# A change to a kernel

A Trainium2 kernel in Tile for eight cores. Each change is traced through the code before it is run; then its result is given, and at the end why.

## The inputs

From the reference program:

~~~python
D_MODEL = 1024
BATCH = 1
SEQ = 256
DEPTH = 2
POOL_WINDOWS = (2, 4, 8, 16)
POOL_GROUPS = len(POOL_WINDOWS)
POOL_GROUP_DIM = D_MODEL // POOL_GROUPS
POOL_WIDTH = POOL_GROUPS * POOL_GROUP_DIM
ATTN_GROUPS = ((128, 1), (512, 4), (2048, 16))
HEADS_PER_GROUP = 4
N_HEADS = HEADS_PER_GROUP * len(ATTN_GROUPS)
HEAD_DIM = D_MODEL // 8
ATTN_WIDTH = N_HEADS * HEAD_DIM
ATTN_OUT = HEADS_PER_GROUP * HEAD_DIM
Q_BLOCK = 64
NEG_INF = -1e30
N_BUCKETS = 32
MAX_DISTANCE = 1024
D_FF = ((8 * D_MODEL // 3 + 255) // 256) * 256
CONV_WIDTH = 3
EPS = 1e-6
SPLITS = [int(s) for s in np.cumsum([POOL_WIDTH, ATTN_WIDTH, ATTN_WIDTH, ATTN_WIDTH, D_MODEL])]
IN_WIDTH = POOL_WIDTH + 3 * ATTN_WIDTH + 2 * D_MODEL
kernel_name = "hybrid_pool_dilated_attn_convffn_encoder"
_drawn_inputs = setup_float32
def setup_float32(seed: int = 0) -> dict:
    key = jax.random.key(0)
    ks = jax.random.split(key, 16)
    f32 = jnp.float32
    def nrm(k, shape, scale):
        return jax.random.normal(k, shape, f32) * scale
    return {
        "x": nrm(ks[0], (BATCH, SEQ, D_MODEL), 1.0),
        "w_in": nrm(ks[1], (DEPTH, D_MODEL, IN_WIDTH), D_MODEL ** -0.5),
        "w_pool": nrm(ks[2], (DEPTH, POOL_GROUPS, POOL_GROUP_DIM, POOL_GROUP_DIM), POOL_GROUP_DIM ** -0.5),
        "pool_scale": 1.0 + nrm(ks[3], (DEPTH, POOL_WIDTH), 0.02),
        "w_a": nrm(ks[4], (DEPTH, POOL_WIDTH, D_MODEL), POOL_WIDTH ** -0.5),
        "w_b": nrm(ks[5], (DEPTH, ATTN_OUT, D_MODEL), ATTN_OUT ** -0.5),
        "w_o": nrm(ks[6], (DEPTH, D_MODEL, D_MODEL), D_MODEL ** -0.5),
        "norm1": 1.0 + nrm(ks[7], (DEPTH, D_MODEL), 0.02),
        "norm2": 1.0 + nrm(ks[8], (DEPTH, D_MODEL), 0.02),
        "w_up": nrm(ks[9], (DEPTH, D_MODEL, 2 * D_FF), D_MODEL ** -0.5),
        "conv_w": nrm(ks[10], (DEPTH, CONV_WIDTH, D_FF), CONV_WIDTH ** -0.5),
        "conv_b": nrm(ks[11], (DEPTH, D_FF), 0.01),
        "w_down": nrm(ks[12], (DEPTH, D_FF, D_MODEL), D_FF ** -0.5),
        "rel_bias": nrm(ks[13], (N_BUCKETS, N_HEADS), 0.2),
        "norm_f": 1.0 + nrm(ks[14], (D_MODEL,), 0.02),
    }
def setup_float32(seed=0):
    import zlib
    import numpy as np
    out = dict(_drawn_inputs(seed))
    spreads = {}
    factors = {'pool_scale': 4.464,
     'norm1': 3.899,
     'norm2': 2.82,
     'conv_b': 8.0,
     'rel_bias': 3.55,
     'norm_f': 2.887}
    for name, (base, spread) in spreads.items():
        noise = np.random.default_rng([zlib.crc32(name.encode()), seed]).standard_normal(out[name].shape)
        drawn = base * np.exp(spread * noise) if base else spread * noise
        out[name] = __import__('jax').numpy.asarray(drawn.astype(out[name].dtype))
    for name, factor in factors.items():
        out[name] = (out[name] * factor).astype(out[name].dtype)
    return out
def setup_inputs():
    return {k: jnp.asarray(v).astype(jnp.bfloat16) for k, v in setup_float32(0).items()}
~~~

## The kernel

This version passes the check below. Lines that stand in the diff are not repeated here, as marked.

~~~python
import numpy as np
import ml_dtypes
import concourse.bass as bass
from concourse import mybir
from concourse import replica_groups as rg
A = mybir.ActivationFunctionType
OP = mybir.AluOpType
AX = mybir.AxisListType
BF = mybir.dt.bfloat16
F32 = mybir.dt.float32
GROUPS = [list(range(8))]
P = 128
S = 256
D = 1024
DFF = 2816
FC = DFF // 8
FT = [(0, 128), (128, 128), (256, 96)]
NEG = -1.0e30
EPS = 1e-6
ALL8 = ("core_a", "core_b", "hbm")
WINDOWS = (2, 4, 8, 16)
def input_shard_spec():
    return {
        "w_pool": (None, ("core_a", "core_b"), None, "hbm"),
        "pool_scale": (None, ALL8),
        "w_a": (None, None, ALL8),
        "w_b": (None, None, ALL8),
        "w_o": (None, ALL8, None),
        "w_down": (None, ALL8, None),
        "conv_w": (None, None, ALL8),
        "conv_b": (None, ALL8),
    }
def _buckets(rel):
    n = -rel
    half = 16
    ret = (n < 0).astype(np.int32) * half
    n = np.abs(n)
    max_exact = 8
    large = max_exact + (np.log(np.maximum(n, 1) / max_exact)
                         / np.log(1024 / max_exact) * (half - max_exact)).astype(np.int32)
    large = np.minimum(large, half - 1)
    return (ret + np.where(n < max_exact, n, large)).astype(np.int32)
def _onehot():
    out = np.zeros((2, 33, 4, 256), np.float32)
    x = np.arange(255) - 127
    for p in range(2):
        ds = [2 * x - p, 2 * x + 1 - p, 2 * x, 2 * x]
        ok = [np.abs(ds[0]) <= 64, np.abs(ds[1]) <= 64, ds[2] % 4 == 0, ds[3] % 16 == 0]
        for b in range(4):
            bk = np.where(ok[b], _buckets(ds[b]), 32)
            out[p, bk, b, np.arange(255)] = 1.0
            out[p, 32, b, 255] = 1.0
    return out.astype(ml_dtypes.bfloat16)
def _pool_mats():
    perm = np.concatenate([np.arange(0, S, 2), np.arange(1, S, 2)])
    out = np.zeros((4, S, S), np.float32)
    i = np.arange(S)
    for g, w in enumerate(WINDOWS):
        lo = np.clip(i - w // 2, 0, S)
        hi = np.clip(i - w // 2 + w, 0, S)
        t = np.zeros((S, S), np.float32)
        for r in range(S):
            t[lo[r]:hi[r], r] = 1.0 / (hi[r] - lo[r])
            t[r, r] -= 1.0
        out[g] = t[perm][:, perm]
    return out.astype(ml_dtypes.bfloat16)
def kernel(tc, ins, outs):
# ... lines 68 to 75 stand in the diff
        tc.sbuf_pool(name="wt", bufs=1) as wp,
        tc.sbuf_pool(name="sb", bufs=1) as sb,
        tc.sbuf_pool(name="tmp", bufs=2) as tmp,
        tc.sbuf_pool(name="xb", bufs=2) as xb,
        tc.psum_pool(name="ps", bufs=8) as pp,
        tc.tile_pool(name="dr", bufs=1, space=bass.MemoryType.DRAM) as drp,
    ):
        def ps(dt=F32, n=512):
            return pp.tile([P, n], dt, name="ps", tag="ps")
        gates = {}
        def gate_on(ins, key):
            if key and key in gates:
# ... lines 88 to 113 stand in the diff
        WI = [wp.tile([P, 8, 8 * P], BF, name=f"wi{l}", tag=f"wi{l}") for l in range(2)]
        CT0, CT1, CT2, CW, CV0, CGP, CGA = [i * P for i in (0, 1, 2, 3, 5, 6, 7)]
        WPO = [wp.tile([P, 2, P], BF, name=f"wpo{l}") for l in range(2)]
        WA = [wp.tile([P, 8, P], BF, name=f"wa{l}") for l in range(2)]
        WB = [wp.tile([P, 4, P], BF, name=f"wb{l}") for l in range(2)]
        WO = [wp.tile([P, D], BF, name=f"wo{l}") for l in range(2)]
        WU = [wp.tile([P, 8, 2, FC], BF, name=f"wu{l}") for l in range(2)]
        WD = [wp.tile([P, 3, D], BF, name=f"wd{l}") for l in range(2)]
        tmat = wp.tile([P, 2, S], BF, name="tmat")
        chain = []
        def load(out_, in_, gate=None):
            ins_ = nc.sync.dma_start(out=out_, in_=in_)
            if gate:
                gate_on(ins_, gate)
            if len(chain) >= 3:
                tc.add_manual_dep(ins_.ins, chain[-3], mybir.DependencyInfo(mybir.DependencyClass.Sync, mybir.DependencyReason.DATA), reason="three loads in flight")
            chain.append(ins_.ins.name)
# ... lines 131 to 139 stand in the diff
        def load_mid(l, gate=None):
            load(WA[l][:], ins["w_a"][l].rearrange("(k p) f -> p k f", p=P), gate)
            load(WB[l][:], ins["w_b"][l].rearrange("(k p) f -> p k f", p=P), gate)
            load(WO[l][:], ins["w_o"][l], gate)
        def load_up(l, j, gate=None):
            load(WU[l][:, :, j, :], ins["w_up"][l].rearrange("(k p) f -> p k f", p=P)[:, :, bass.ds(spid * FC + j * DFF, FC)], gate)
        def load_down(l, gate=None):
            for i, (o, n) in enumerate(FT):
                load(WD[l][0:n, i, :], ins["w_down"][l, o:o + n, :], gate)
        def window_mid0():
            load_up(0, 1, "mid0")
        def window_up0():
            load_down(0, "up0")
            load_in(1, 0, 4, "up0")
        def window_in1():
            load_in(1, 4, 8, "in1")
            load_pool(1, "in1")
            load_mid(1, "in1")
        def window_up1():
            load_up(1, 1, "up1")
            load_down(1, "up1")
        hooks = {
            "mid0": window_mid0,
            "up0": window_up0,
            "in1": window_in1,
            "mid1": lambda: load_up(1, 0, "mid1"),
            "up1": window_up1,
        }
        def on_gate(key, ins):
# ... lines 169 to 183 stand in the diff
        nc.sync.dma_start(out=cwt[0:6, :], in_=ins["conv_w"][:, :, :].rearrange("l w f -> (l w) f"))
        nc.sync.dma_start(out=cwt[6:8, :], in_=ins["conv_b"][:, :])
        load(xo[:], ins["x"][0].rearrange("(a i two) d -> two a i d", two=2, a=4)[bass.ds(nc.sync.snap(spid // 4), 1), bass.ds(nc.sync.snap(spid % 4), 1), :, :].rearrange("o q i d -> (o q i) d"))
        load_mid(0)
        load_up(0, 0)
        ones = wp.tile([P, P], BF, name="ones")
        nc.vector.memset(ones[:], 1.0)
        one32 = wp.tile([P, 1], F32, name="one32")
        nc.vector.memset(one32[:], 1.0)
        eps = wp.tile([P, 1], F32, name="eps")
        nc.vector.memset(eps[:], EPS)
        scr = wp.tile([P, 1], F32, name="scr")
        def preload(func, after=None):
# ... lines 197 to 211 stand in the diff
        hank = wp.tile([P, 4, P], BF, name="hank")
        base = tvd[:]
        hsrc = bass.AP(tensor=base.tensor, offset=base.offset, ap=[[1, P], [256, 4], [1, P]])
        nc.gpsimd.dma_start(out=hank[:], in_=hsrc)
        cw = wp.tile([P, 3, 8], F32, name="cw")
        h0 = sb.tile([P, 256], F32, name="h0")
        cd = [wp.tile([P, 3, 3, P], BF, name=f"cd{l}") for l in range(2)]
        def conv_diags(l):
            for i, (o, n) in enumerate(FT):
# ... lines 221 to 226 stand in the diff
                nc.vector.tensor_copy(cw[0:n, i, :], pt[0:n, i * 8:(i + 1) * 8])
            pt = ps(BF, 1024)
            for k in range(8):
                nc.tensor.transpose(pt[:, k * 32:(k + 1) * 32], xo[:, k * P:(k + 1) * P], ident[0:32, 0:32])
            nc.vector.tensor_copy(h0[:], pt[:, 0:256])
        xg0 = sb.tile([P, 2, 8, P], BF, name="xg0")
        diag = sb.tile([P, 2, P], F32, name="diag")
        onesf = sb.tile([P, P], F32, name="onesf")
        nc.vector.memset(onesf[:], 1.0)
        ssq = sb.tile([P, 2], F32, name="ssq")
        junk = sb.tile([P, 2, D], BF, name="junk")
        rsc0 = sb.tile([P, 2], F32, name="rsc0")
        rs0 = sb.tile([P, 256], F32, name="rs0")
        preload(A.Sqrt)
# ... lines 241 to 247 stand in the diff
        nc.scalar.activation(rsc0[:], ssq[:], A.Sqrt, scale=1.0 / D, bias=eps[:])
# ... lines 249 to 281 stand in the diff
            sps = ps()
            for i in range(NP):
# ... lines 284 to 297 stand in the diff
            r_ = tmp.tile([P, 32], F32, name="r_")
            rq = tmp.tile([P, 32], F32, name="rq")
            nc.scalar.activation(rq[:], sps[:, 0:32], A.Sqrt, scale=1.0 / D, bias=eps[:])
            nc.vector.reciprocal(r_[:], rq[:])
# ... lines 302 to 309 stand in the diff
            parts = []
            for hb in range(NP):
                part = xb.tile([P, 8, MB, 32], BF, name=f"part{tag}{hb}", tag=f"part{hb}")
                for i in range(MB):
                    if given:
                        pt = given(hb * MB + i)
                    else:
                        pt = ps()[:, 0:256]
                        mms(pt, hb * MB + i)
                    dst = part[:, :, i, :]
                    src = pt.rearrange("p (s t) -> p s t", t=32)
                    if i % 2 == 0:
                        nc.vector.tensor_copy(dst, src)
                    else:
                        nc.scalar.copy(dst, src)
                parts.append(part)
            return parts
        def mixer(l, xc, full, rs, h):
            wi = WI[l]
            par = lambda k: xc[:, bass.ds(tp1, 1), k, :].rearrange("p o t -> p (o t)")
            def proj_T(dst_ps, col):
                for k in range(8):
                    nc.tensor.matmul(dst_ps, wi[:, k, col:col + P], full(k), start=(k == 0), stop=(k == 7))
            comb = tmp.tile([P, 2, 3, 256], BF, name="comb")
# ... lines 334 to 340 stand in the diff
                        mine = t[:, arm.logical % 2]
                        cc.remote_dma(mine, mine, remote_sem=cc.sems[i], pid=pe.peer_pid, routing_id=pe.peer_routing_id, dma_engine_mask=pe.peer_dma_mask)
                    cc.wait_inc(cc.sems[i], 16, acquire=[t[:]])
                qk_scale = float(P) ** -0.25
                pa, pb = ps(), ps()
                proj_T(pa[:, 0:256], CT0)
                if l == 0:
                    spread_rs0()
                proj_T(pa[:, 256:512], CT1)
                proj_T(pb[:, 0:256], CT2)
                t2 = lambda e: comb[:, bass.ds(e, 1), 2, :].rearrange("p o t -> p (o t)")
                for i_ in range(2):
                    nc.vector.scalar_tensor_tensor(comb[:, bass.ds(vp, 1), i_, :].rearrange("p o t -> p (o t)"), pa[:, i_ * 256:(i_ + 1) * 256], qk_scale, rs, OP.mult, OP.mult)
                nc.vector.scalar_tensor_tensor(t2(vp), pb[:, 0:256], qk_scale, rs, OP.mult, OP.mult)
                if l:
                    rsc = tmp.tile([P, 2], F32, name="rsc")
                    prs = ps()
                    for j in range(2):
                        nc.tensor.matmul(prs[:, j:j + 1], rs[0:1, j * P:(j + 1) * P], one32[0:1, :], start=True, stop=True)
                    nc.vector.tensor_copy(rsc[:], prs[:, 0:2])
                else:
                    rsc = rsc0
                rscp = tmp.tile([P, 1], F32, name="rscp")
                nc.vector.tensor_copy(rscp[:], rsc[:, bass.ds(vp, 1)])
                to_peer(comb, 0)
                pu, pv = ps(), ps()
                for j in range(2):
                    for k in range(8):
                        nc.tensor.matmul(pu[:, j * 256:(j + 1) * 256], xc[:, j, k, :], wi[:, k, CW:CW + 256], start=(k == 0), stop=(k == 7))
                for k in range(8):
                    nc.tensor.matmul(pv[:, 0:P], par(k), wi[:, k, CV0:CV0 + P], start=(k == 0), stop=(k == 7))
                for j in range(2):
                    nc.scalar.activation(uvv[:, bass.ds(ap_, 1), 2 * j:2 * j + 2, :].rearrange("p o a t -> p (o a t)"), pu[:, j * 256:(j + 1) * 256],
                                         A.Copy, scale=rsc[:, j:j + 1])
                nc.vector.tensor_scalar(uvv[:, bass.ds(vp, 1), 4, :].rearrange("p o t -> p (o t)"), pv[:, 0:P],
                                        rscp[:], None, OP.mult)
# ... lines 377 to 383 stand in the diff
                nmx = tmp.tile([P, 1], F32, name="nmx")
                nc.vector.reduce_max(nmx[:], lg[:], axis=AX.X, negate=True)
                pr = tmp.tile([P, 512], BF, name="pr")
                ssum = tmp.tile([P, 1], F32, name="ssum")
                nc.scalar.activation(pr[:], lg[:], A.Exp, bias=nmx[:], accum_out=ssum[:])
# ... lines 389 to 395 stand in the diff
                    proj_T(pg[:, 0:256], c)
                    gin = tmp.tile([P, 256], BF, name="tgf")
                    nc.vector.tensor_tensor(gin[:], pg[:, 0:256], rs, OP.mult)
                    nc.scalar.activation(tg[:, i, :], gin[:], A.Tanh, scale=0.5)
                if l:
                    gate(0, CGP)
                pl = tmp.tile([P, 2, 256], BF, name="pl")
                pp_ = ps()
                for ct in range(2):
                    for j in range(2):
                        nc.tensor.matmul(pp_[:, ct * 256:(ct + 1) * 256], uvv[:, 0, 2 * j + ct, :], tmat[:, j, :], start=(j == 0), stop=(j == 1))
                nc.scalar.copy(pl[:], pp_[:].rearrange("p (c t) -> p c t", c=2))
                po2 = ps()
                for ct in range(2):
                    nc.tensor.matmul(po2[:, 0:256], WPO[l][:, ct, :], pl[:, ct, :], start=(ct == 0), stop=(ct == 1))
                pot = tmp.tile([P, 256], BF, name="pot")
                nc.scalar.activation(pot[:], po2[:, 0:256], A.Copy, scale=gv[:, 40 + l:41 + l])
                inc = cc.remote_dma_broadcast_einops(ag_p[:], pot[:], remote_sem=cc.sems[2], repeat="R p f -> S p R f")
                cc.wait_inc(cc.sems[2], inc, acquire=[ag_p[:]])
                pt = ps()
                for b in range(4):
                    nc.tensor.matmul(pt[:, b * P:(b + 1) * P], pr[:, b * P:(b + 1) * P], dg[:], start=True, stop=True)
                pT = tmp.tile([P, 4, P], BF, name="pT")
                nc.vector.tensor_copy(pT[:], pt[:].rearrange("p (b t) -> p b t", b=4))
                po = ps()
                vop = [uvv[:, 0, 4, :], uvv[:, 1, 4, :]] + [
                    uvv[:, 1, 0:4, :].rearrange("p (j c) t -> p j c t", j=2)[:, bass.ds(tp1, 1), c, :].rearrange("p o t -> p (o t)") for c in range(2)]
                for b in range(4):
                    nc.tensor.matmul(po[:, 0:P], vop[b], pT[:, b, :], start=(b == 0), stop=(b == 3))
                at = tmp.tile([P, P], BF, name="at")
                nc.vector.tensor_copy(at[:], po[:, 0:P])
                inc = cc.remote_dma_broadcast_einops(ag_a[:], at[:], remote_sem=cc.sems[3], repeat="R p f -> S p R f")
                cc.wait_inc(cc.sems[3], inc, acquire=[ag_a[:]])
                if not l:
                    gate(0, CGP)
                    late_setup()
# ... lines 432 to 453 stand in the diff
                o, n = FT[i]
                for k in ks:
                    mm = nc.tensor.matmul(dst[0:n, 0:256], WU[l][:, k, j, o:o + n], full(k), start=(k == 0), stop=(k == 7))
                    if k == 0 and i == 0 and j == 0:
                        on_gate(f"up{l}", mm)
            def conv(i):
                o, n = FT[i]
                asb = tmp.tile([P, 258], BF, name="asb")
                nc.gpsimd.memset(asb[:, 0:1], 0.0)
                nc.gpsimd.memset(asb[:, 257:258], 0.0)
                nc.vector.tensor_tensor(asb[0:n, P + 1:257], pa[i][0:n, 0:P], rs[0:n, 0:P], OP.mult)
                nc.vector.tensor_tensor(asb[0:n, 1:P + 1], pa[i][0:n, P:256], rs[0:n, P:256], OP.mult)
                pc = ps()
                for tap in (0, 2, 1):
                    if tap == 1:
                        nc.tensor.matmul(pc[0:n, 0:P], cd[l][0:n, i, 1, 0:n], asb[0:n, P + 1:257], start=False, stop=False)
                        nc.tensor.matmul(pc[0:n, P:256], cd[l][0:n, i, 1, 0:n], asb[0:n, 1:P + 1], start=False, stop=True)
                    else:
                        src = asb[0:n, tap // 2:tap // 2 + 257]
                        src = bass.AP(tensor=src.tensor, offset=src.offset, ap=[list(src.ap[0]), [P + 1, 2], [1, P]])
                        nc.tensor.matmul(pc[0:n, 0:256], cd[l][0:n, i, tap, 0:n], src, start=(tap == 0), stop=False)
                ge = tmp.tile([P, 256], BF, name="ge", bufs=3)
                nc.scalar.activation(ge[0:n, :], pc[0:n, 0:256], A.Gelu_apprx_tanh, bias=cw[0:n, i, 6 + l:7 + l])
                ges[i] = ge
            def gate(i):
                o, n = FT[i]
                pgr = tmp.tile([P, 256], BF, name="pgr")
                nc.vector.tensor_tensor(pgr[0:n, :], pg[i][0:n, 0:256], rs[0:n, :], OP.mult)
# ... lines 482 to 510 stand in the diff
        for i in range(NP):
            for j in range(2):
                src = xr[i][:, 4 * j:4 * j + 4, :].rearrange("p r (m t) -> p m r t", t=32)
                dst = xc[:, j, MB * i:MB * i + MB, :].rearrange("p m (r t) -> p m r t", t=32)
                cp = nc.vector.tensor_copy(dst, src)
                if i == NP - 1 and j == 0:
                    on_gate("in1", cp)
        h, full, xr, rs = mixer(1, xc, full, rs, h)
        xs, r_ = ffn(1, full, rs, h)
        xn = sb.tile([P, 8, 32], BF, name="xn")
# ... lines 521 to 527 stand in the diff
        fin = wp.tile([P, 8, 8 * P], BF, name="fin", tag="wi0")[0:32]
        with tc.collective(replica_groups=GROUPS, shared_outs=[fin], sems=1) as cc:
            inc = cc.remote_dma_broadcast_einops(fin, on[:], remote_sem=cc.sems[0], repeat="R p f -> S p R f")
            cc.wait_inc(cc.sems[0], inc, acquire=[fin])
        ov = out[0].rearrange("(a i two) d -> two a i d", two=2, a=4)
        for two in range(2):
            eng = nc.sync if two == 0 else nc.scalar
            eng.dma_start(out=ov[two].rearrange("a i d -> i a d"), in_=fin[:, 4 * two:4 * two + 4, :])
~~~

## The check

Each version is built for the chip and then run in the instruction-level simulator with its race detector on. The run must end, and the outputs must be finite and agree with the reference within bounds. A version can fail by a data race, a semaphore race, a deadlock, NaN or inf, wrong values, a read of memory that it has not written, or a refusal by the build. The simulator fills memory that was never written with NaN and refuses most reads of bytes that still belong to an earlier tile. Tile gives a tile its slot at its first write; tiles of one tag take their slots in the order in which the code first writes them, while other ready work may be reordered; a deadlock over slots is found when the kernel is built.

## Change 1, to the kernel above

~~~diff
--- before.py
+++ after.py
@@ -68,8 +68,7 @@
     nc = tc.nc
     out = outs[0]
     ident_np = np.eye(P, dtype=np.float32).astype(ml_dtypes.bfloat16)
-    c_id = nc.inline_tensor(ident_np, name="c_id")
-    c_anti = nc.inline_tensor(np.ascontiguousarray(ident_np[::-1]), name="c_anti")
+    c_id = nc.inline_tensor(np.concatenate([ident_np, ident_np[::-1]], axis=1), name="c_id")
     c_hot = nc.inline_tensor(_onehot(), name="c_hot")
     c_pool = nc.inline_tensor(_pool_mats(), name="c_pool")
     with (
@@ -88,26 +87,24 @@
                 tc.add_manual_dep(ins.ins, gates[key], mybir.DependencyInfo(mybir.DependencyClass.Sync, mybir.DependencyReason.DATA), reason="load window")
             return ins
         xf = sb.tile([P, 2, D], BF, name="xf")
-        ident = wp.tile([P, P], BF, name="ident")
-        anti = wp.tile([P, P], BF, name="anti")
+        idt = wp.tile([P, 2 * P], BF, name="idt")
+        ident, anti = idt[:, 0:P], idt[:, P:2 * P]
         for j in range(2):
             nc.scalar.dma_start(out=xf[64 * j:64 * j + 64], in_=ins["x"][0].rearrange("(q i two) d -> q i two d", two=2, q=2)[j])
-        nc.scalar.dma_start(out=ident[:], in_=c_id[:, :])
+        nc.scalar.dma_start(out=idt[:], in_=c_id[:, :])
         spid = nc.sync.partition_id()
         sh = nc.sync.snap(spid // 2)
         sp = nc.sync.snap(spid % 2)
-        shp = nc.sync.snap(sh * sp)
-        cw0 = nc.s_assert_within(nc.sync.snap(sh * 256 - shp * P + sp * 4608), 0, 7552)
-        cw1 = nc.s_assert_within(nc.sync.snap(sh * 256 - shp * P + sp * 4992 + P), 0, 7552)
         vp = nc.vector.snap(nc.vector.partition_id() % 2)
         apid = nc.scalar.partition_id()
         ap_ = nc.scalar.snap(apid % 2)
-        ah = nc.scalar.snap(apid // 2)
         tpid = nc.tensor.partition_id()
+        th = nc.tensor.snap(tpid // 2)
         tp1 = nc.tensor.snap(tpid % 2)
-        rb = wp.tile([33, 3], BF, name="rb")
-        hot = wp.tile([33, 4, 256], BF, name="hot")
-        sm = sb.tile([42, P], BF, name="sm")
+        rb = wp.tile([33, 12], BF, name="rb")
+        hot = wp.tile([33, 2, 1024], BF, name="hot")
+        sm2 = sb.tile([26, P], BF, name="sm2")
+        sm = sb.tile([16, P], BF, name="sm")
         cwt = sb.tile([8, FC], BF, name="cwt")
         xo = sb.tile([32, D], BF, name="xo")
         nc.vector.memset(rb[:], NEG)
@@ -131,9 +128,9 @@
         def load_win(l, cols, off, gate=None):
             load(WI[l][:, :, cols:cols + P], ins["w_in"][l].rearrange("(k p) f -> p k f", p=P)[:, :, bass.ds(off, P)], gate)
         def load_in(l, lo, hi, gate=None):
-            for c, off in ((CT0, sh * P + sp * 1024 + 1024), (CT1, sh * P + sp * 512 + 2560), (CT2, sh * P + sp * 2048 + 1536),
-                           (CW, cw0), (CW + P, cw1),
-                           (CV0, sh * P + 4096), (CGP, spid * P + 5632), (CGA, spid * P + 6656))[lo:hi]:
+            for c, off in [f() for f in (lambda: (CT0, sh * P + sp * 1024 + 1024), lambda: (CT1, sh * P + sp * 512 + 2560), lambda: (CT2, sh * P + sp * 2048 + 1536),
+                           lambda: (CW, cwo[0]), lambda: (CW + P, cwo[1]),
+                           lambda: (CV0, sh * P + 4096), lambda: (CGP, spid * P + 5632), lambda: (CGA, spid * P + 6656))[lo:hi]]:
                 load_win(l, c, off, gate)
         def load_pool(l, gate=None):
             load(WPO[l][:], ins["w_pool"][l, 0].rearrange("(j p) d -> p j d", p=P), gate)
@@ -169,15 +166,16 @@
             gates[key] = ins.ins.name
             if key in hooks:
                 hooks[key]()
-        for i, nm in enumerate(("norm1", "norm2")):
-            nc.scalar.dma_start(out=sm[16 * i:16 * i + 16, :], in_=ins[nm][:, :].rearrange("l (k p) -> (l k) p", p=P))
-        nc.scalar.dma_start(out=sm[32:40, :], in_=ins["norm_f"][:].rearrange("(k p) -> k p", p=P))
-        nc.scalar.dma_start(out=sm[40:42, :], in_=ins["pool_scale"][:, :])
-        nc.scalar.dma_start(out=hot[:], in_=c_hot[:, :, :, :].rearrange("a k b x -> k a b x")[:, bass.ds(ap_, 1), :, :].rearrange("k a b x -> k (a b) x"))
-        for g in range(3):
-            nc.scalar.dma_start(out=rb[0:32, g:g + 1], in_=ins["rel_bias"][:, bass.ds(ah + 4 * g, 1)])
-        load_in(0, 0, 6)
-        load(anti[:], c_anti[:, :])
+        nc.scalar.dma_start(out=sm[0:16, :], in_=ins["norm1"][:, :].rearrange("l (k p) -> (l k) p", p=P))
+        nc.gpsimd.dma_start(out=rb[0:32, :], in_=ins["rel_bias"][:, :])
+        nc.gpsimd.dma_start(out=hot[:], in_=c_hot[:, :, :, :].rearrange("a k b x -> k a (b x)"))
+        nc.gpsimd.dma_start(out=sm2[0:16, :], in_=ins["norm2"][:, :].rearrange("l (k p) -> (l k) p", p=P))
+        nc.gpsimd.dma_start(out=sm2[16:24, :], in_=ins["norm_f"][:].rearrange("(k p) -> k p", p=P))
+        nc.gpsimd.dma_start(out=sm2[24:26, :], in_=ins["pool_scale"][:, :])
+        load_in(0, 0, 3)
+        shp = nc.sync.snap(sh * sp)
+        cwo = [nc.s_assert_within(nc.sync.snap(o), 0, 7552) for o in (sh * 256 - shp * P + sp * 4608, sh * 256 - shp * P + sp * 4992 + P)]
+        load_in(0, 3, 6)
         load_pool(0)
         load(tmat[:], c_pool[:, :, :].rearrange("g (j p) t -> p g j t", p=P)[:, bass.ds(sh, 1), :, :].rearrange("p g j t -> p (g j) t"))
         load_in(0, 6, 8)
@@ -197,15 +195,15 @@
             nc.scalar.activation(scr[0:1, :], eps[0:1, :] if after is None else after, func, scale=0.0)
         gv = wp.tile([P, 42], F32, name="gv")
         pt = ps(BF, 1024)
-        nc.tensor.transpose(pt[:, 0:42], sm[:], ident[0:42, 0:42])
-        nc.vector.tensor_copy(gv[:], pt[:, 0:42])
+        nc.tensor.transpose(pt[:, 0:16], sm[0:16, :], ident[0:16, 0:16])
+        nc.vector.tensor_copy(gv[:, 0:16], pt[:, 0:16])
         tv = sb.tile([1, 4, 256], BF, name="tv")
         for b2 in range(2):
             pt = ps()
             for b in range(2):
                 blk = b2 * 2 + b
                 g = max(0, blk - 1)
-                nc.tensor.matmul(pt[0:1, b * 256:(b + 1) * 256], rb[:, g:g + 1], hot[:, blk, :], start=True, stop=True)
+                nc.tensor.matmul(pt[0:1, b * 256:(b + 1) * 256], rb[:, bass.ds(th + 4 * g, 1)], hot[:, bass.ds(tp1, 1), blk * 256:blk * 256 + 256].rearrange("k o x -> k (o x)"), start=True, stop=True)
             nc.vector.tensor_copy(tv[:, 2 * b2:2 * b2 + 2, :], pt[0:1, :].rearrange("o (b x) -> o b x", b=2))
         tvd = drp.tile([1, 1024], BF, name="tvd")
         nc.gpsimd.dma_start(out=tvd[:], in_=tv[:].rearrange("o b x -> o (b x)"))
@@ -221,6 +219,9 @@
                 for q in range(3):
                     nc.vector.tensor_scalar(cd[l][0:n, i, q, :], ident[0:n, :], cw[0:n, i, 3 * l + q:3 * l + q + 1], None, OP.mult)
         def late_setup():
+            pt = ps(BF, 1024)
+            nc.tensor.transpose(pt[:, 0:26], sm2[:], ident[0:26, 0:26])
+            nc.vector.tensor_copy(gv[:, 16:42], pt[:, 0:26])
             pt = ps(BF, 1024)
             for i, (o, n) in enumerate(FT):
                 nc.tensor.transpose(pt[0:n, i * 8:(i + 1) * 8], cwt[:, o:o + n], ident[0:8, 0:8])
@@ -241,7 +242,7 @@
         for k in range(8):
             pt = ps(BF, 1024)
             for j in range(2):
-                nc.tensor.transpose(pt[:, j * P:(j + 1) * P], xf[:, j, k * P:(k + 1) * P], ident[:])
+                nc.tensor.transpose(pt[:, j * P:(j + 1) * P], xf[:, j, k * P:(k + 1) * P], ident)
             nc.vector.tensor_scalar(xg0[:, :, k, :], pt[:, 0:256].rearrange("p (j t) -> p j t", j=2), gv[:, k:k + 1], None, OP.mult)
         for j in range(2):
             nc.scalar.activation(junk[:, j, :], xf[:, j, :], A.Square, accum_out=ssq[:, j:j + 1])
@@ -249,33 +250,27 @@
         preload(A.Exp, rsc0[0:1, 0:1])
         nc.vector.reciprocal(rsc0[:], rsc0[:])
         for j in range(2):
-            nc.vector.tensor_scalar(diag[:, j, :], ident[:], rsc0[:, j:j + 1], None, OP.mult)
+            nc.vector.tensor_scalar(diag[:, j, :], ident, rsc0[:, j:j + 1], None, OP.mult)
         def spread_rs0():
             pt = ps()
             for j in range(2):
                 nc.tensor.matmul(pt[:, j * P:(j + 1) * P], onesf[:], diag[:, j, :], start=True, stop=True)
             nc.vector.tensor_copy(rs0[:], pt[:, 0:256])
-        def exchange(name, pieces, kind, pat):
-            dsts = [xb.tile(shape, dt, name=f"{name}{i}", tag=f"{name[:2]}{i}") for i, (shape, dt, _) in enumerate(pieces)]
-            with tc.collective(replica_groups=GROUPS, shared_outs=[d[:] for d in dsts], sems=len(pieces)) as cc:
-                for i, (_, _, fn) in enumerate(pieces):
-                    inc = cc.remote_dma_broadcast_einops(dsts[i][:], fn(), remote_sem=cc.sems[i], **{kind: pat})
-                    cc.wait_inc(cc.sems[i], inc, acquire=[dsts[i][:]])
-            return dsts
-        NP = 4
+        NP = 2
         MB = 8 // NP
-        def residual_norm(tag, parts, h, scale, gi, key, nxt, final=False):
+        def landings(tag):
+            W = 8 // NP * 32
+            rcs = [xb.tile([P, 8, W], BF, name=f"rc{tag}{i}", tag=f"rc{i}") for i in range(NP)]
+            xr = [xb.tile([P, 8, W], BF, name=f"xr{tag}{i}", tag=f"xr{i}") for i in range(NP)]
+            xr.append(xb.tile([P, 8, 32], F32, name=f"xr{tag}r", tag="xrr"))
+            return rcs, xr
+        def send(cc, i, dst, src, kind, pat):
+            inc = cc.remote_dma_broadcast_einops(dst[:], src, remote_sem=cc.sems[i], **{kind: pat})
+            cc.wait_inc(cc.sems[i], inc, acquire=[dst[:]])
+        def residual_norm(cc, s0, rcs, xr, tag, parts, h, scale, gi, key, nxt, final=False):
             W = MB * 32
-            gb = lambda i: gv[:, gi * 8 + MB * i:gi * 8 + MB * i + MB].unsqueeze(2).broadcast_to([P, MB, 32])
-            v3 = lambda ap: ap.rearrange("p (m t) -> p m t", t=32)
-            hg = tmp.tile([P, 256], F32, name="hg")
             for i in range(NP):
-                sl = slice(i * W, (i + 1) * W)
-                nc.gpsimd.tensor_tensor(v3(hg[:, sl]), v3(h[:, sl]), gb(i), OP.mult)
-            gs = tmp.tile([P, 8], F32, name="gs")
-            nc.gpsimd.tensor_scalar(gs[:], gv[:, gi * 8:gi * 8 + 8], scale, None, OP.mult)
-            rcs = exchange(f"rc{tag}", [([P, 8, W], BF, (lambda i=i: parts[i][:].rearrange("p s m t -> p s (m t)"))) for i in range(NP)],
-                           "rearrange", "R p S f -> S p R f")
+                send(cc, s0 + i, rcs[i], parts[i][:].rearrange("p s m t -> p s (m t)"), "rearrange", "R p S f -> S p R f")
             hn = sb.tile([P, 256], F32, name=f"h{tag}")
             sq = tmp.tile([P, 256], BF, name="sq")
             xs = tmp.tile([P, NP, W], F32 if final else BF, name=f"xs{int(final)}")
@@ -284,14 +279,14 @@
                 sl = slice(i * W, (i + 1) * W)
                 acc = ps()
                 for r in range(8):
-                    mm = nc.tensor.matmul(acc[:, 0:W], ident[:], rcs[i][:, r, :], start=(r == 0), stop=(r == 7))
+                    mm = nc.tensor.matmul(acc[:, 0:W], ident, rcs[i][:, r, :], start=(r == 0), stop=(r == 7))
                     if i == 0 and r == 0:
                         on_gate(key, mm)
-                for m in range(MB):
-                    c = slice(m * 32, m * 32 + 32)
-                    q = i * MB + m
-                    nc.vector.scalar_tensor_tensor(xs[:, i, c], acc[:, c], gs[:, q:q + 1], hg[:, q * 32:q * 32 + 32], OP.mult, OP.add)
                 nc.vector.scalar_tensor_tensor(hn[:, sl], acc[:, 0:W], scale, h[:, sl], OP.mult, OP.add)
+                nc.vector.tensor_tensor(xs[:, i, :].rearrange("p (m t) -> p m t", t=32), hn[:, sl].rearrange("p (m t) -> p m t", t=32),
+                                        gv[:, gi * 8 + MB * i:gi * 8 + MB * i + MB].unsqueeze(2).broadcast_to([P, MB, 32]), OP.mult)
+                if not final:
+                    send(cc, s0 + NP + i, xr[i], xs[:, i, :], "repeat", "R p f -> S p R f")
                 nc.scalar.activation(sq[:, sl], hn[:, sl], A.Square)
             for m in range(8):
                 nc.tensor.matmul(sps[:, 0:32], ones[:], sq[:, m * 32:(m + 1) * 32], start=(m == 0), stop=(m == 7))
@@ -302,8 +297,7 @@
             if final:
                 return xs, r_
             preload(nxt, rq[0:1, 0:1])
-            pc = [([P, 8, W], BF, (lambda i=i: xs[:, i, :])) for i in range(NP)] + [([P, 8, 32], F32, lambda: r_[:])]
-            xr = exchange(f"xr{tag}", pc, "repeat", "R p f -> S p R f")
+            send(cc, s0 + 2 * NP, xr[NP], r_[:], "repeat", "R p f -> S p R f")
             full = lambda k: xr[k // MB][:].rearrange("p r (m t) -> p r m t", t=32)[:, :, k % MB, :]
             return hn, full, xr, xr[NP][:].rearrange("p r t -> p (r t)")
         def partial_out(tag, mms, given=None):
@@ -334,7 +328,8 @@
             uvv = tmp.tile([P, 2, 5, P], BF, name="uvv")
             ag_a = xb.tile([P, 8, P], BF, name=f"aga{l}", tag="aga")
             ag_p = xb.tile([P, 8, 256], BF, name=f"agp{l}", tag="agp")
-            with tc.collective(replica_groups=GROUPS, shared_outs=[comb[:], uvv[:], ag_a[:], ag_p[:]], sems=4) as cc:
+            rcs, xr = landings(f"m{l}")
+            with tc.collective(replica_groups=GROUPS, shared_outs=[t[:] for t in (comb, uvv, ag_a, ag_p, *rcs, *xr)], sems=5 + 2 * NP) as cc:
                 def to_peer(t, i):
                     for arm in tc.SwitchCoreId([mybir.EngineType.Pool], n=128):
                         pe = rg.get_hbm_peer(arm.pa)
@@ -377,7 +372,7 @@
                 to_peer(uvv, 1)
                 lg = ps()
                 qs = lambda src, kind: comb[:, src, kind, :].rearrange("p (j t) -> p j t", j=2)[:, bass.ds(tp1, 1), :].rearrange("p o t -> p (o t)")
-                nc.tensor.matmul(lg[:], anti[:], hank[:].rearrange("p b x -> p (b x)"), start=True, stop=False)
+                nc.tensor.matmul(lg[:], anti, hank[:].rearrange("p b x -> p (b x)"), start=True, stop=False)
                 nc.tensor.matmul(lg[:, 0:256], qs(0, 0), comb[:, 0, 1, :], start=False, stop=False)
                 nc.tensor.matmul(lg[:, 256:384], qs(0, 2), qs(1, 1), start=False, stop=False)
                 nc.tensor.matmul(lg[:, 384:512], qs(1, 0), qs(1, 2), start=False, stop=True)
@@ -389,7 +384,7 @@
                 rsum = tmp.tile([P, 1], F32, name="rsum")
                 nc.vector.reciprocal(rsum[:], ssum[:])
                 dg = tmp.tile([P, P], BF, name="dg")
-                nc.vector.tensor_scalar(dg[:], ident[:], rsum[:], None, OP.mult)
+                nc.vector.tensor_scalar(dg[:], ident, rsum[:], None, OP.mult)
                 tg = tmp.tile([P, 2, 256], BF, name="tg")
                 def gate(i, c):
                     pg = ps()
@@ -432,22 +427,22 @@
                 gate(1, CGA)
                 preload(A.Sqrt, tg[0:1, 1, 0:1])
                 conv_diags(l)
-            ya = ps()
-            for k in range(8):
-                mm = nc.tensor.matmul(ya[:, 0:256], WA[l][:, k, :], ag_p[:, k, :], start=(k == 0), stop=(k == 7))
-                if k == 0:
-                    on_gate(f"mid{l}", mm)
-            t1 = tmp.tile([P, 256], BF, name="t1")
-            nc.vector.scalar_tensor_tensor(t1[:], tg[:, 0, :], 1.0, ya[:, 0:256], OP.add, OP.mult)
-            yb = ps()
-            for hh in range(4):
-                nc.tensor.matmul(yb[:, 0:256], WB[l][:, hh, :], ag_a[:, 2 * hh:2 * hh + 2, :].rearrange("p r t -> p (r t)"), start=(hh == 0), stop=(hh == 3))
-            t2 = tmp.tile([P, 256], BF, name="t2")
-            nc.vector.scalar_tensor_tensor(t2[:], tg[:, 1, :], 1.0, yb[:, 0:256], OP.add, OP.mult)
-            mg = tmp.tile([P, 256], BF, name="mg")
-            nc.vector.tensor_tensor(mg[:], t1[:], t2[:], OP.add)
-            parts = partial_out(f"m{l}", lambda dst, m: nc.tensor.matmul(dst, WO[l][:, m * P:(m + 1) * P], mg[:], start=True, stop=True))
-            return residual_norm(f"m{l}", parts, h, 0.5, 2 + l, f"rsm{l}", A.Gelu_apprx_tanh)
+                ya = ps()
+                for k in range(8):
+                    mm = nc.tensor.matmul(ya[:, 0:256], WA[l][:, k, :], ag_p[:, k, :], start=(k == 0), stop=(k == 7))
+                    if k == 0:
+                        on_gate(f"mid{l}", mm)
+                t1 = tmp.tile([P, 256], BF, name="t1")
+                nc.vector.scalar_tensor_tensor(t1[:], tg[:, 0, :], 1.0, ya[:, 0:256], OP.add, OP.mult)
+                yb = ps()
+                for hh in range(4):
+                    nc.tensor.matmul(yb[:, 0:256], WB[l][:, hh, :], ag_a[:, 2 * hh:2 * hh + 2, :].rearrange("p r t -> p (r t)"), start=(hh == 0), stop=(hh == 3))
+                t2 = tmp.tile([P, 256], BF, name="t2")
+                nc.vector.scalar_tensor_tensor(t2[:], tg[:, 1, :], 1.0, yb[:, 0:256], OP.add, OP.mult)
+                mg = tmp.tile([P, 256], BF, name="mg")
+                nc.vector.tensor_tensor(mg[:], t1[:], t2[:], OP.add)
+                parts = partial_out(f"m{l}", lambda dst, m: nc.tensor.matmul(dst, WO[l][:, m * P:(m + 1) * P], mg[:], start=True, stop=True))
+                return residual_norm(cc, 4, rcs, xr, f"m{l}", parts, h, 0.5, 2 + l, f"rsm{l}", A.Gelu_apprx_tanh)
         def ffn(l, full, rs, h):
             pa, pg, acts, ges, pgr = {}, {}, {}, {}, {}
             def up(dst, i, j, ks):
@@ -482,29 +477,31 @@
                 ac = sb.tile([P, 256], BF, name=f"ac{l}{i}")
                 nc.vector.tensor_tensor(ac[0:n, :], ges[i][0:n, :], pgr[0:n, :], OP.mult)
                 acts[i] = ac
-            for i in range(3):
-                pa[i], pg[i] = ps(), ps()
-            for kk in range(0, 8, MB):
+            rcs, xr = landings(f"f{l}")
+            with tc.collective(replica_groups=GROUPS, shared_outs=[t[:] for t in (*rcs, *([] if l else xr))], sems=1 + 2 * NP) as cc:
                 for i in range(3):
-                    up(pa[i], i, 0, range(kk, kk + MB))
-            conv(0)
-            up(pg[0], 0, 1, range(8))
-            conv(1)
-            gate(0)
-            up(pg[1], 1, 1, range(8))
-            conv(2)
-            gate(1)
-            up(pg[2], 2, 1, range(8))
-            gate(2)
-            preload(A.Sqrt, ges[2][0:1, 0:1])
-            pd = [ps() for _ in range(4)]
-            dn = lambda m: pd[m // 2][:, (m % 2) * 256:(m % 2) * 256 + 256]
-            for i in range(3):
-                o, n = FT[i]
-                for m in range(8):
-                    nc.tensor.matmul(dn(m), WD[l][0:n, i, m * P:(m + 1) * P], acts[i][0:n, :], start=(i == 0 and m % 2 == 0), stop=(i == 2 and m % 2 == 1))
-            parts = partial_out(f"f{l}", None, dn)
-            return residual_norm(f"f{l}", parts, h, 1.0, (1 if l == 0 else 4), f"rsf{l}", A.Exp, final=(l == 1))
+                    pa[i], pg[i] = ps(), ps()
+                for kk in range(0, 8, MB):
+                    for i in range(3):
+                        up(pa[i], i, 0, range(kk, kk + MB))
+                conv(0)
+                up(pg[0], 0, 1, range(8))
+                conv(1)
+                gate(0)
+                up(pg[1], 1, 1, range(8))
+                conv(2)
+                gate(1)
+                up(pg[2], 2, 1, range(8))
+                gate(2)
+                preload(A.Sqrt, ges[2][0:1, 0:1])
+                pd = [ps() for _ in range(4)]
+                dn = lambda m: pd[m // 2][:, (m % 2) * 256:(m % 2) * 256 + 256]
+                for i in range(3):
+                    o, n = FT[i]
+                    for m in range(8):
+                        nc.tensor.matmul(dn(m), WD[l][0:n, i, m * P:(m + 1) * P], acts[i][0:n, :], start=(i == 0 and m % 2 == 0), stop=(i == 2 and m % 2 == 1))
+                parts = partial_out(f"f{l}", None, dn)
+                return residual_norm(cc, 0, rcs, xr, f"f{l}", parts, h, 1.0, (1 if l == 0 else 4), f"rsf{l}", A.Exp, final=(l == 1))
         h, full, xr, rs = mixer(0, xg0, lambda k: xg0[:, :, k, :], rs0[:], h0)
         h, full, xr, rs = ffn(0, full, rs, h)
         xc = sb.tile([P, 2, 8, P], BF, name="xc")
@@ -521,7 +518,7 @@
         nc.vector.tensor_tensor(xn[:], xs[:].rearrange("p i (m t) -> p (i m) t", t=32), r_[:].unsqueeze(1).broadcast_to([P, 8, 32]), OP.mult)
         po = ps(BF, 1024)
         for m in range(8):
-            nc.tensor.transpose(po[0:32, m * P:(m + 1) * P], xn[:, m, :], ident[:])
+            nc.tensor.transpose(po[0:32, m * P:(m + 1) * P], xn[:, m, :], ident)
         on = sb.tile([32, D], BF, name="on")
         nc.vector.tensor_copy(on[:, 0:512], po[0:32, 0:512])
         nc.scalar.copy(on[:, 512:1024], po[0:32, 512:1024])
~~~

### Trace

1. The diff, in order.
 - Constants: `c_anti` is folded into `c_id`, now 128 x 256.
 - Tiles: `idt` [128, 256] replaces `ident`/`anti`; `rb` grows to [33, 12], `hot` to [33, 2, 1024]; `sm` splits into `sm` [16, 128] and `sm2` [26, 128].
 - Registers: `ah` goes and `th` arrives on the tensor engine; `cw0`/`cw1` become the list `cwo`, made later.
 - `load_in` builds its offsets through lambdas.
 - DMAs: small loads move to the gpsimd queue, and `load_in(0, 0, 6)` is split at 3.
 - `gv`: columns 0:16 are written at setup, 16:42 in `late_setup`.
 - Bias matmuls take runtime column offsets.
 - `exchange` becomes `landings` and `send`; NP goes 4 to 2; `hg` and `gs` go.
 - Mixer and ffn each run inside one collective, with 5 + 2·2 = 9 and 1 + 2·2 = 5 semaphores.

2. Identity and anti-identity. `np.concatenate([ident_np, ident_np[::-1]], axis=1)` gives columns 0..127 the identity and 128..255 the reversed rows. `ident, anti = idt[:, 0:P], idt[:, P:2 * P]` matches. One DMA writes all 256 columns before any transpose. Later slices such as `ident[0:26, 0:26]` stay within the first half. Values are unchanged.

3. `load_in` and `cwo`. Is `cwo` read before it exists? For `load_in(0, 0, 3)` the tuple of lambdas is sliced `[lo:hi]` first, and only the three CT lambdas are called. `cwo` is then made, and `load_in(0, 3, 6)` calls the CW, CW+P and CV0 lambdas. The hooks for layer 1 run later still. The extremes of the first offset: sh=3, sp=0 gives 768; sh=3, sp=1 gives 768 - 384 + 4608 = 4992. The second reaches 768 - 384 + 4992 + 128 = 5504. Both lie under 7552.

4. Bias operands. `rb[:, bass.ds(th + 4 * g, 1)]` has th 0..3 and g 0..2, so columns 0..11 of 12. The old per-core gather used the same column, `ah + 4 * g`. Row 32 keeps NEG from the memset, since the DMA writes rows 0:32. `hot[:, bass.ds(tp1, 1), blk * 256:...]` runs to 1024 at blk=3. The one-partition outputs, each 256 wide, remain within one 2 KiB bank. `hot` costs 2 KiB more per partition, while the `rc`/`xr` landings keep their byte totals (4 x 1 KiB becomes 2 x 2 KiB per copy).

5. Landings and slots. Tags `rc0`, `rc1`, `xr0`, `xr1`, `xrr` have two slots each. Writers in code order are m0, f0, m1, f1. m1 reuses m0's slots, and m0's `xr` was last read in ffn(0), before mixer(1) opens. f1 reuses f0's `rcs`, already summed. Its `xr` tiles are neither shared nor written, because `final` returns before any `xr` send. No slot cycle appears from these lines.

6. Semaphores. The mixer uses 0..3 for its own exchanges, then s0=4: indices 4 and 5 for `rc`, 6 and 7 for `xr`, and 8 for `r_`. Nine were asked for. ffn uses 0..4 of 5; the final ffn uses 0 and 1. No index is shared by two transfers.

7. `residual_norm`. With NP=2, MB=4, W=128: i=0 takes `gv` columns gi*8 .. gi*8+3, i=1 the next four. `hn[:, sl]` is written before the product reads it, and `xs[:, i, :]` is written before its send. For k=5, `full` reads `xr[1]`, m=1, which is right. The algebra, (scale·acc + h)·g, equals the removed `gs`/`hg` form. Dropping `hg` removes only its own readers.

8. The split of `gv`. Setup now does `nc.vector.tensor_copy(gv[:, 0:16], pt[:, 0:16])`. Columns 16:42 are written only by `nc.vector.tensor_copy(gv[:, 16:42], pt[:, 0:26])` inside `late_setup`. The column map is unchanged: 0:16 norm1, 16:32 norm2, 32:40 norm_f, 40:42 pool_scale (`sm2[24:26]` lands at 16 + 24 = 40). So which reads of 16:42 come before the call?
 - Layer 0's input scaling reads `gv[:, k:k + 1]`, k 0..7: written at setup.
 - `residual_norm` m0 reads gi=2, columns 16:24, after `late_setup` in code order: closed.
 - In the mixer, `nc.scalar.activation(pot[:], po2[:, 0:256], A.Copy, scale=gv[:, 40 + l:41 + l])` reads column 40 at l=0.

9. Order of that last read. In `mixer(0, ...)` the code runs `po2`, then the `pot` activation, then the `ag_p` broadcast and its wait, then `pt`, `pT`, `po`, `at` and the `ag_a` broadcast. Only after those comes `if not l:` / `gate(0, CGP)` / `late_setup()`. The call stayed where it stood; before the change the one transpose at setup filled all 42 columns. Could reordering save it? Dependencies follow the code order: the read is traced first and the write of column 40 second, a write-after-read, so the copy is held behind the activation. There is no edge from the write to the read, and the semaphores that Tile makes enforce the wrong direction.

10. What the activation sees. `gv` is a `wp` tile with one slot whose first write covered columns 0:16, and no other printed line writes column 40. The per-partition scale therefore comes from bytes never written, which the simulator has filled with NaN. All 128 partitions and all eight cores meet it, on every schedule. If it were let through, `pot` would be all NaN and would spread through `ag_p` into `ya` and the output. Layer 1 reads column 41 after `late_setup`, which is fine.

11. Remaining places. `cw` and the conv diagonals still follow `late_setup` in code order. `late_setup` takes one more `ps` tile, read at once by a copy, so its bank frees. The output transposes use `ident` as an AP, with shapes unchanged.

12. Weighing. The only fault found is certain: at layer 0 the pool scale column is read before `late_setup` writes it. Nothing above suggests an earlier refusal or race. The forecast is a read of never-written memory; NaN in the outputs would be the same fault seen one step later.

Verdict before the run: it reads memory that it has not written, or goes out of bounds (chance of passing: 3 in 100).

### Result

The version read memory that it had not written, or went out of bounds.

~~~text
concourse.bass_interp.WorkerFailure: Worker process crashed during simulation: 3 (exit code 1), 4 (exit code 1), 5 (exit code 1), 6 (exit code 1)
Worker 3 raised RuntimeError: Attempt to read data for sbuf tensor gv_250 (id: 33) accessed memory that's uninitialized
(The other workers' errors are in this exception's `raised`, and on stderr.)
~~~

## Trying a fix

Steps 8 to 10 found this: the message's `gv_250` is the tile `gv`, whose column 40 scales `pot` at layer 0 before `late_setup` writes 16:42. Workers 3 to 6 are listed. Writing that range before `po2` orders every printed reader after it.

~~~diff
--- before.py
+++ after.py
@@ -221,7 +221,4 @@
         def late_setup():
             pt = ps(BF, 1024)
-            nc.tensor.transpose(pt[:, 0:26], sm2[:], ident[0:26, 0:26])
-            nc.vector.tensor_copy(gv[:, 16:42], pt[:, 0:26])
-            pt = ps(BF, 1024)
             for i, (o, n) in enumerate(FT):
                 nc.tensor.transpose(pt[0:n, i * 8:(i + 1) * 8], cwt[:, o:o + n], ident[0:8, 0:8])
@@ -401,4 +398,8 @@
                         nc.tensor.matmul(pp_[:, ct * 256:(ct + 1) * 256], uvv[:, 0, 2 * j + ct, :], tmat[:, j, :], start=(j == 0), stop=(j == 1))
                 nc.scalar.copy(pl[:], pp_[:].rearrange("p (c t) -> p c t", c=2))
+                if not l:
+                    pt = ps(BF, 1024)
+                    nc.tensor.transpose(pt[:, 0:26], sm2[:], ident[0:26, 0:26])
+                    nc.vector.tensor_copy(gv[:, 16:42], pt[:, 0:26])
                 po2 = ps()
                 for ct in range(2):
~~~

The copy into `gv[:, 16:42]` now precedes the `pot` activation in code order, so the read waits for it; the later readers also follow. The split setup and separate `sm2` loads stay. The patch moves one brief `ps` tile earlier and adds none, so slot exhaustion looks unlikely. The main risk is a second fault hidden behind the first, in the merged collectives or in the final ffn's unwritten `xr` tiles. The odds still favour a pass. Chance of passing: 82 in 100.

The patched version passed the check.

The run confirms the cause: with the copy of columns 16 to 41 ahead of the read, the check passes; the patched version was not run on a chip. The patch cures the fault and keeps the split loads. It gives up part of the deferral, since layer 0's `pot` activation now waits for the `sm2` loads, their transpose and the copy. The matmuls of `po2` do not read `gv`, so anywhere before the `pot` activation in code order would have served for the copy.

## Why change 1 failed

The deciding rule is that a tile's bytes must be written before they are read, and it comes from the message and the check. Before the change, the setup's copy of all 42 columns at once protected the layer 0 activation. A chip would be harmed too (not run): by the code, ScalarE would scale by whatever SBUF held, giving wrong pooled values.

The trace in hindsight. The forecast was right, and by the real cause. Steps 8 to 10 decided it. Two steps are loosely worded. In step 5, the `xr` sends inside the loop are skipped for the final ffn by `if not final:`; the return skips only the last one. In step 3, the lowest first offset is 0, at sh=0 and sp=0, which is also within bounds. The result settles that the read of step 9 is met in a run and refused before any NaN spreads. The patched version leaves the rest of the change as it was, so the doubts closed in steps 2 to 7 also hold in the simulator. Step 11 can be checked in full, since the kernel and the diff together print the whole conv setup.

To carry over. When a change splits one initialisation of a tile into an early and a late part, list every read of the late columns, indices such as `40 + l` included, and check that each stands after the late write in code order.
